# A change to a kernel

A Trainium2 kernel in raw Bass. Each change is traced through the code before it is run; then its result is given, and at the end why.

## The inputs

From the reference program:

~~~python
D_MODEL = 1024
BATCH = 1
SEQ = 256
DEPTH = 2
D_FF = 2816
GDN_HEADS = 8
GDN_DK = 128
GDN_DV = 128
GDN_CONV = 4
CHUNK = 64
CNV_CH = 1024
CNV_K = 31
W_Q = GDN_HEADS * GDN_DK
W_K = GDN_HEADS * GDN_DK
W_V = GDN_HEADS * GDN_DV
W_Z = GDN_HEADS * GDN_DV
W_BETA = GDN_HEADS
W_A = GDN_HEADS
W_GLU = 2 * CNV_CH
W_GATE = 2 * D_MODEL
SPLITS = [int(s) for s in np.cumsum([W_Q + W_K + W_V, W_Z, W_BETA, W_A, W_GLU])]
P_IN = W_Q + W_K + W_V + W_Z + W_BETA + W_A + W_GLU + W_GATE
RMS_EPS = 1e-6
LN_EPS = 1e-5
DEPTH_2 = 4
N_MIXERS = 3
N_GLA = (DEPTH_2 + 2) // 3
N_MLA = (DEPTH_2 + 1) // 3
N_CONV = DEPTH_2 // 3
ALPHA = (2 * DEPTH_2) ** 0.25
BETA = (8 * DEPTH_2) ** -0.25
PLE_DIM = 256
D_FF_2 = 4 * D_MODEL
MAX_OFFSET = 4096
GLA_HEADS = 4
GLA_DK = D_MODEL // 2 // GLA_HEADS
GLA_DV = D_MODEL // GLA_HEADS
GLA_GATE_RANK = 16
GLA_TAU = 16.0
GLA_HK = GLA_HEADS * GLA_DK
GLA_HV = GLA_HEADS * GLA_DV
GLA_IN = 2 * GLA_HK + GLA_HV + D_MODEL + GLA_GATE_RANK
MLA_V = 128
def setup_inputs(seed=0):
    out = dict(first_inputs(seed))
    for name, value in second_inputs(seed + 1).items():
        if name != "x":
            out[name + "_2"] = value
    return out
def setup_inputs(seed=0):
    import zlib
    import numpy as np
    out = dict(_drawn_inputs(seed))
    spreads = {}
    factors = {'ffn1_norm_pre': 3.005,
     'ffn1_norm_post': 4.3,
     'mix_norm_post': 3.378,
     'gdn_norm_w': 4.89,
     'cnv_pw1_b': 4.12,
     'cnv_ln_g': 4.02,
     'cnv_ln_b': 4.433,
     'cnv_b_o': 2.833,
     'ffn2_norm_pre': 5.16,
     'ffn2_norm_post': 7.564,
     'gla_b_gate_2': 8.0,
     'gla_norm_g_2': 8.0,
     'mla_q_norm_2': 8.0,
     'mla_kv_norm_2': 8.0}
    for name, (base, spread) in spreads.items():
        noise = np.random.default_rng([zlib.crc32(name.encode()), seed]).standard_normal(out[name].shape)
        drawn = base * np.exp(spread * noise) if base else spread * noise
        out[name] = __import__('jax').numpy.asarray(drawn.astype(out[name].dtype))
    for name, factor in factors.items():
        out[name] = (out[name] * factor).astype(out[name].dtype)
    return out
~~~

## The kernel

This version passes the check below. Parts that the changes do not touch are left out, as marked.

~~~python
from contextlib import ExitStack
import numpy as np
import concourse.bass as bass
from concourse import mybir
F32 = mybir.dt.float32
F32R = mybir.dt.float32r
I32 = mybir.dt.int32
ALU = mybir.AluOpType
ACT = mybir.ActivationFunctionType
AX = mybir.AxisListType
P = 128
D = 1024
SEQ = 256
NT = SEQ // P
KC = D // P
UW = 1024
# ... lines 17 to 26 left out
CH = 64
CONV1 = 4
CONVB = 31
LH, LDV = 4, 256
# ... lines 31 to 61 left out
def row_layout():
    rows = []
# ... lines 64 to 72 left out
def unit_list():
# ... lines 74 to 76 left out
    def rows(w, i, kc, col=0, width=UW):
        u.append(("R", w, i, kc, col, width))
# ... lines 79 to 100 left out
    for i, kind in enumerate(KINDS):
# ... lines 102 to 113 left out
        elif kind == "mla":
            for k in range(0, KC, 2):
                rows("mla_w_in_2", j, k, 0, 512)
            rows("mla_w_in_2", j, 0, 512, MR)
            for c in range(0, MH, 4):
                feature("mla_uq_nope", j, c * P, 2, 4)
            rows("mla_uq_rope", j, 0, 0, 512)
            for c in range(0, MH, 4):
                feature("mla_uk", j, c * P, 2, 4)
            for k in range(2):
                rows("mla_uv", j, k)
            for k in range(KC):
                rows("mla_w_out_2", j, k)
        else:
            for c in range(KC):
                feature("conv_w_in_2", j, D + c * P)
                feature("conv_w_in_2", j, 2 * D + c * P)
            for c in range(KC):
                feature("conv_w_in_2", j, c * P)
            for k in range(KC):
                rows("conv_w_out_2", j, k)
        for first in range(0, FF2_C, FF2_HALF):
            part = range(first, min(first + FF2_HALF, FF2_C))
            for c in part:
# ... lines 138 to 147 stand in the diff
    s, c = np.arange(P)[:, None], np.arange(P)[None, :]
    same = (s // CH) == (c // CH)
    mats = [s == c, same & (s <= c), same & (s < c), same, (s < CH) & (c >= 0), (s >= CH) & (c >= 0)]
    out = [m.astype(np.float32) for m in mats] + [np.full((P, P), 1.0 / D, np.float32)]
# ... lines 152 to 159 left out
def stage_list():
    s, prev = [], "x_in"
    r = 0
    for i in range(L1):
        for part in ("ffn1", "mix", "ffn2"):
            tag = f"{part}.{i}"
            s.append(("norm", tag, prev, (part, i)))
            then = f"mix.{i}" if part == "ffn1" else f"ffn1.{i + 1}" if i + 1 < L1 else None
            if part == "mix":
                s += [("glu", tag, i), ("project16", tag), ("qkv", tag, i), ("mixer", tag, i),
                      ("turn", tag + ".y", None), ("gdn_out", tag, i, r), ("project", tag + ".cnv", 4),
                      ("blend", tag),
                      ("turn", tag + ".o", None), ("project", tag + ".out", 4), ("post", tag, r + 1, 1.0, f"ffn2.{i}")]
# ... lines 173 to 175 left out
                r += 1
            prev = tag
    for i, kind in enumerate(KINDS):
# ... lines 179 to 185 stand in the diff
GROUPS = GH // GROUP
GROUP_STEPS = 10 + 2 * len(LEVELS)
MAIN_STEPS = NT * GROUPS * GROUP_STEPS
# ... lines 189 to 207 left out
class Signals:
# ... lines 209 to 211 left out
    def sem(self, name):
        if name not in self.sems:
            self.sems[name] = self.ctx.enter_context(self.nc.semaphore(name))
            self.count[name] = 0
        return self.sems[name]
    def up(self, name, *keys, by=1):
        sem = self.sem(name)
        self.count[name] += by
        for key in keys:
            self.at[name, key] = self.count[name]
        return sem, by
    def reached(self, name, key):
        return self.sem(name), self.plan[name, key] if self.plan else 1
def emit(nc, io, plan, last=None):
# ... lines 226 to 230 left out
    with ctx:
        sg = Signals(nc, ctx, plan)
        up, when = sg.up, sg.reached
        def sb(name, shape, dt=F32, stack=ctx):
            return stack.enter_context(nc.sbuf_tensor(name, shape, dt))
# ... lines 236 to 238 left out
        x = sb("x_res", [P, NT, D])
        xn = sb("xn", [P, NT, D])
# ... lines 241 to 244 left out
        row = sb("row", [P, 2, 2, D])
# ... lines 246 to 248 left out
        ff = ExitStack()
        hid_hi = sb("hid_hi_part", [P, FF2_HALF, SEQ], F32R, ff)
        hid_lo = sb("hid_lo_part", [P, FF2_HALF, SEQ], F32R, ff)
# ... lines 252 to 257 stand in the diff
        ff.close()
        m1 = ExitStack()
        qkvT = sb("qkvT", [P, 24, SEQ], F32, m1)
        zs = sb("zs", [P, NT, D], F32, m1)
        ga = sb("ga", [P, NT, D], F32, m1)
        gb = sb("gb", [P, NT, D], F32, m1)
# ... lines 264 to 271 left out
        hsq = xn[:, :, :].rearrange("p t (c s) -> p (t c) s", s=SEQ)
# ... lines 273 to 327 left out
        def acc(bank, t):
            return ps[:, bank + 2 * t:bank + 2 * t + 2, :].rearrange("p a b -> p (a b)")
# ... lines 330 to 333 left out
        w_in = [sg.sem(f"w_in{n}") for n in range(NS)]
# ... lines 335 to 345 left out
        def _(sp):
            sp.dma_start(x[:, :, :], io["x"]).then_inc(sg.sem("x_in"), 16)
            sp.dma_start(const[:, C_ID, :], io["const"][:, C_ID]).then_inc(sg.sem("ident_in"), 16)
            sp.dma_start(cols[:, :], io["cols"]).then_inc(sg.sem("cols_in"), 16)
            for s in range(NS):
                sp.dma_start(w_raw[:, s, :], io["weights"][s]).then_inc(w_in[s], 16)
            sp.dma_start(const[:, C_ID + 1:, :], io["const"][:, C_ID + 1:]).then_inc(sg.sem("const_in"), 16)
            rounds = NU // NS
            with sp.Fori(1, rounds) as r:
                for s in range(NS):
                    sp.wait_ge(sg.sem("w_lo"), r * NS + (s + 1 - NS))
                    sp.dma_start(w_raw[:, s, :], io["weights"][r * NS + s]).then_inc(w_in[s], 16)
            for n in range(rounds * NS, NU):
                sp.wait_ge(sg.sem("w_lo"), n + 1 - NS)
                sp.dma_start(w_raw[:, n % NS, :], io["weights"][n]).then_inc(w_in[n % NS], 16)
            for t in range(NT):
                sp.wait_ge(*when("x_new", ("end", t)))
                sp.dma_start(io["out"][:, t], x[:, t, :]).then_inc(sg.sem("stored"), 16)
            sp.wait_ge(sg.sem("stored"), 16 * NT)
        @block.tensor
        def _(pe):
# ... lines 367 to 369 left out
            def next_unit():
                u = used[0]
                used[0] += 1
                pe.wait_ge(sg.sem("w_lo"), u + 1)
# ... lines 374 to 392 left out
            def last_units(tag, parts):
                slots = []
                for t in range(NT):
                    for n, (hi, lo, ready) in enumerate(parts):
# ... lines 397 to 402 left out
                        if t == NT - 1:
                            last_.then_inc(*up("w_used", *([("product", tag)] if n == LAST - 1 else [])))
                    if t == 0:
                        last_.then_inc(*up("product_0", tag))
            def project(tag, bank, source=(h_hi, h_lo), ready=None, more=None):
# ... lines 408 to 424 left out
                        if t == NT - 1:
                            last_.then_inc(*up("turned", (tag, c)))
# ... lines 427 to 434 stand in the diff
                if heads_out:
                    pe.wait_ge(*when("y_raw", (tag[:-2], NT - 1, GROUPS - 1)))
                turn(tag, zs if heads_out else xn, ("y", tag))
            def ffn(tag, n, half, gated):
                chunk = 0
                for first in range(0, n, half):
                    part = range(first, min(first + half, n))
                    for c in part:
                        if chunk >= 4:
                            pe.wait_ge(*when("hid_gated" if gated else "relu", (tag, chunk - 4)))
                        s = next_unit()
                        last_ = feature_chunk(s, ps[:, chunk % 4, 0:SEQ], h_hi, h_lo, KC,
                                              ready=tag if chunk == 0 else None)
                        if gated:
                            last_.then_inc(*up("w_used"))
                            s = next_unit()
                            last_ = feature_chunk(s, ps[:, chunk % 4, SEQ:2 * SEQ], h_hi, h_lo, KC)
                        last_.then_inc(*up("w_used", ("up", tag, chunk)))
                        chunk += 1
# ... lines 454 to 502 left out
            def side(tag):
                def product(what):
                    for k in range(KC):
# ... lines 506 to 508 left out
                        last_.then_inc(*up("w_used", *([("product", f"{tag}.{what}")] if k == KC - 1 else [])))
# ... lines 510 to 513 left out
                pe.wait_ge(*when("evacuated", (tag + ".z", 1)))
                yield from product("ga")
                pe.wait_ge(*when("evacuated", (tag + ".ga", 1)))
                yield from product("gb")
                pe.wait_ge(*when("evacuated", (tag + ".gb", 1)))
# ... lines 519 to 522 left out
            def conv_mean(tag, n, src, bank):
                for t in range(NT):
                    for c in range(KC):
                        if n == 0:
                            pe.wait_ge(*when("conv", (tag, c)))
# ... lines 528 to 536 left out
            def gdn_out(tag, i, r):
                pe.wait_ge(*when("ln_center", tag))
                for k in range(KC):
# ... lines 540 to 543 left out
                    last_.then_inc(*up("w_used", *([("product", tag + ".gdn")] if k == KC - 1 else [])))
# ... lines 545 to 550 left out
            def delta(tag, i):
                before = None
                for t, g in ((t, g) for t in range(NT) for g in range(GROUPS)):
# ... lines 554 to 556 left out
                    if before is None:
                        pe.wait_ge(sg.sem("const_in"), 16)
# ... lines 559 to 643 left out
            def gla(tag, j):
                def chunk(c):
# ... lines 646 to 704 left out
                for ci in range(4):
                    t, r = ci // 2, slice((ci % 2) * CH, (ci % 2 + 1) * CH)
                    if ci == 0:
                        pe.wait_ge(*when("evacuated", (tag + ".r", 1)))
# ... lines 709 to 724 left out
            def mla(tag, j):
# ... lines 726 to 769 left out
                for k in range(2):
# ... lines 771 to 773 left out
                    last_.then_inc(*up("w_used", *([("product", tag + ".v")] if k == 1 else [])))
# ... lines 775 to 783 left out
                pe.wait_ge(*when("evacuated", (tag + ".v", 1)))
# ... lines 785 to 809 left out
                turn(tag + ".y", xn, ("y", tag + ".y"))
            def conv(tag, j):
# ... lines 812 to 818 left out
                for c in range(KC):
                    if c < 4:
                        pe.wait_ge(*when("cu", (tag, c + 4)))
                    else:
# ... lines 823 to 835 stand in the diff
                         "g": main}.get(tag.rsplit(".", 1)[1])
                more = ("gdn_read", (main, 1)) if tag.endswith("cnv") else None
                project(tag, bank, (c_hi, c_lo) if tag.endswith("cnv") else (h_hi, h_lo), ready, more)
            def nothing(*args):
                pass
# ... lines 841 to 847 stand in the diff
        @block.scalar
        def _(act):
            made, pos, owed = [0], [0], [0]
            A = nc.scalar.activation
            def weights(n):
                pos[0] += n
                while made[0] < min(pos[0] + NS, NU):
                    u, s = made[0], made[0] % NS
                    made[0] += 1
                    wd = unit_width(UNITS[u])
                    act.wait_ge(w_in[s], 16 * (u // NS + 1))
                    if u >= NS:
                        act.wait_ge(sg.sem("w_used"), u - NS + 1)
                    A(w_hi[:, s, 0:wd], w_raw[:, s, 0:wd], ACT.Copy).then_inc(*up("w_hi", u))
            def ahead(n, last):
                for k in range(n - LAST if last else n):
                    weights(1)
                owed[0] = LAST if last else 0
            def take(tag, scale=None, n=KC):
                for c in range(n):
# ... lines 868 to 870 left out
                    A(h_hi[:, c, :], src, ACT.Copy, scale=sc).then_inc(*up("h_hi", (tag, c)))
                weights(owed[0])
                owed[0] = 0
            def turn(tag, key=None):
                take(tag)
            def norm(tag, prev, key):
                if prev == "x_in":
                    for t in range(NT):
                        act.wait_ge(*when("x_new", (prev, t)))
                        A(xn[:, t, :], x[:, t, :], ACT.Square,
                          accum_out=st[:, 0, 4 + t:5 + t]).then_inc(*up("sumsq", (tag, t)))
                    weights(0)
                    act.wait_ge(sg.sem("cols_in"), 16)
                take(tag, lambda c: col(key, c))
            def product_wait(name, t):
                if t == 0:
                    act.wait_ge(*when("product_0", name))
                else:
# ... lines 889 to 897 stand in the diff
                    part = range(first, min(first + half, n))
                    for c in part:
                        act.wait_ge(*when("w_used", ("up", tag, chunk)))
                        s = chunk % 2
                        if chunk >= 2:
                            act.wait_ge(*when("hid_gated" if gated else "hid_lo", (tag, chunk - 2)))
                        if gated:
                            A(act_out[:, s, :], ps[:, chunk % 4, 0:SEQ], ACT.Silu).then_inc(*up("silu", (tag, chunk)))
                        else:
                            A(act_out[:, s, :], ps[:, chunk % 4, 0:SEQ], ACT.Relu).then_inc(*up("relu", (tag, chunk)))
                        weights(2 if gated else 1)
# ... lines 909 to 914 stand in the diff
                for t in range(NT):
                    product_wait(tag + ".out" if tag.startswith("mix") else tag, t)
                    for n in range(2):
# ... lines 918 to 923 left out
                    if then:
                        act.wait_ge(*when("x_new", (tag, t)))
                        A(xn[:, t, :], x[:, t, :], ACT.Square,
                          accum_out=st[:, 0, 4 + t:5 + t]).then_inc(*up("sumsq", (then, t)))
            def ln(tag, r):
                for t in range(NT):
# ... lines 930 to 935 stand in the diff
                    if c < 24:
                        act.wait_ge(*when("w_used", ("qkv", tag, c)))
# ... lines 938 to 940 left out
                        A(pre[:, c % 2, CONV1 - 1:], src, ACT.Copy).then_inc(*up("pre_in", (tag, c)))
                        if c >= 2:
                            act.wait_ge(*when("silu_qkv", (tag, c - 2)))
                        A(cacc[:, c % 2, :], src, ACT.Copy, scale=col(("convw", i), c * CONV1 + CONV1 - 1)).then_inc(*up("pre", (tag, c)))
# ... lines 945 to 948 left out
            def project(tag, bank):
                main, what = tag.rsplit(".", 1)
                ahead(KC, what in ("out", "cnv"))
# ... lines 952 to 959 stand in the diff
                if tag.startswith("gla"):
                    act.wait_ge(*when("w_used", ("small", tag)))
                    A(lg[:, :, :], ps[:, 4:6, 0:16], ACT.Copy).then_inc(*up("lg", tag))
# ... lines 963 to 979 left out
            def nothing(*args):
                pass
            def side(tag, i):
                def product(what, out, f):
# ... lines 984 to 988 left out
                    act.wait_ge(*when("w_used", ("product", f"{tag}.{what}")))
                    for t in range(NT):
                        A(out[:, t, :], acc(4, t), f).then_inc(*up("evacuated", (f"{tag}.{what}", t)))
# ... lines 992 to 997 left out
            def gdn_out(tag, i, r):
# ... lines 999 to 1002 left out
                for first in (0, KC // 2):
# ... lines 1004 to 1006 left out
                    for c in range(first, first + KC // 2):
                        act.wait_ge(*when("cnv_act", (tag, c)))
                        A(c_hi[:, c, :], hsq[:, c, :], ACT.Copy).then_inc(*up("h_hi", (tag + ".c", c)))
                    weights(2)
            def delta(tag, i):
                for t, g in ((t, g) for t in range(NT) for g in range(GROUPS)):
# ... lines 1013 to 1029 left out
                    for n, w in enumerate((0, 1, 4, 5)):
                        act.wait_ge(*when("turned", ("hm", key, n)))
                        A(W[w][:, :, :], heads_in(n), ACT.Copy).then_inc(*up("hm", (key, n)))
# ... lines 1033 to 1037 left out
                    for n in range(1, len(LEVELS)):
                        act.wait_ge(*when("mt", (key, n)))
                        A(W[6][:, :, :], heads_in(0), ACT.Copy).then_inc(*up("x_out", (key, n)))
# ... lines 1041 to 1043 left out
                    A(W[0][:, :, :], heads_in(0), ACT.Copy).then_inc(*up("u_out", key))
                    act.wait_ge(*when("wT", key))
                    A(W[4][:, :, :], heads_in(1), ACT.Copy).then_inc(*up("wT_out", key))
# ... lines 1047 to 1056 left out
            def gla(tag, j):
                def chunk(c):
# ... lines 1059 to 1063 left out
                def side():
                    for what, out, f in (("v", lv, ACT.Copy), ("r", lr, ACT.Silu)):
# ... lines 1066 to 1070 left out
                        act.wait_ge(*when("w_used", ("product", f"{tag}.{what}")))
                        for t in range(NT):
                            A(out[:, t, :], acc(4, t), f).then_inc(*up("evacuated", (f"{tag}.{what}", t)))
# ... lines 1074 to 1079 left out
                A(lgT[0:16, :], ps[0:16, 6, 0:SEQ], ACT.Copy).then_inc(*up("lgT_out", tag))
# ... lines 1081 to 1106 left out
                for t in range(NT):
                    act.wait_ge(*when("lkdT", (tag, t)))
                    A(lkd[:, t], ps[:, 2 + t, :].rearrange("p (h k) -> p h k", k=P), ACT.Copy).then_inc(*up("lkd_out", (tag, t)))
                for t in range(NT):
                    act.wait_ge(*when("lo", (tag, 2 * t + 1)))
                    A(xn[:, t, :], acc(4, t), ACT.Square).then_inc(*up("out_square", (tag, t)))
                take(tag + ".y")
            def mla(tag, j):
# ... lines 1115 to 1120 left out
                for t in range(NT):
                    A(mc[:, t, :], ps[:, 4 + t, :], ACT.Copy).then_inc(*up("mc_out", (tag, t)))
# ... lines 1123 to 1126 left out
                A(mkr[:, :, MR:], ps[:, 6, 0:P].rearrange("p (t n) -> p t n", t=NT), ACT.Copy).then_inc(*up("mkr_out", tag))
                take(tag + ".c", lambda c: col(("qnorm", 0), c) if c < 2 else col(("kvnorm", 0), c - 2), 4)
                for n in range(2):
                    for c in range(MH):
# ... lines 1131 to 1133 left out
                        A(out, ps[:, g % 4, 0:SEQ], ACT.Copy).then_inc(*up("mT", (tag, g)))
                        if c % 4 == 3:
                            weights(1)
                    if n == 0:
                        weights(1)
                        act.wait_ge(*when("w_used", ("mqr", tag)))
                        for t in range(NT):
                            A(mqr[:, t, :], ps[:, 4 + t, :], ACT.Copy).then_inc(*up("mqr_out", (tag, t)))
                weights(2)
                act.wait_ge(*when("w_used", ("product", tag + ".v")))
                for t in range(NT):
                    A(mv[:, t, :], acc(4, t), ACT.Copy).then_inc(*up("evacuated", (tag + ".v", t)))
                act.wait_ge(*when("turned", (tag + ".r", 0)))
                A(mqrT[:, :, :], acc(0, 0).rearrange("p (c t) -> p c t", t=SEQ), ACT.Copy).then_inc(*up("rT_out", "half"))
                A(mkrT[:, :], ps[:, 2, 0:SEQ], ACT.Copy).then_inc(*up("rT_out", tag))
                for t in range(NT):
# ... lines 1150 to 1153 left out
                    A(mpT[:, :, :, :], ps[:, 4:8, :].rearrange("p b (h k q) -> p (b h) k q", h=2, k=NT), ACT.Copy).then_inc(*up("mpT_out", (tag, t)))
                take(tag + ".y")
            def conv(tag, j):
                for c in range(KC):
# ... lines 1158 to 1160 left out
                    A(ctmp[:, c % 2, :], ps[:, c % 4, 0:SEQ], ACT.Copy).then_inc(*up("ctmp", (tag, c)))
                    weights(2)
                for c in range(KC):
                    weights(1)
                act.wait_ge(*when("w_used", ("cb", tag, KC - 1)))
# ... lines 1166 to 1176 stand in the diff
        @block.vector
        def _(dve):
            made, pos, owed, steps, taps = [0], [0], [0], [0], [None]
            V = nc.vector
            def link(ins):
                steps[0] += 1
                ins.then_inc(*up("v_step", steps[0]))
                dve.wait_ge(sg.sem("v_step"), steps[0])
            def weights(n):
                pos[0] += n
                while made[0] < min(pos[0] + NS, NU):
                    u, s = made[0], made[0] % NS
                    made[0] += 1
                    wd = unit_width(UNITS[u])
                    dve.wait_ge(*when("w_hi", u))
                    V.tensor_tensor(w_lo[:, s, 0:wd], w_raw[:, s, 0:wd], w_hi[:, s, 0:wd].bitcast(F32), ALU.subtract).then_inc(*up("w_lo", u))
            def ahead(n, last):
                for k in range(n - LAST if last else n):
                    weights(1)
                owed[0] = LAST if last else 0
# ... lines 1197 to 1213 left out
            def product_wait(name, t):
                if t == 0:
                    dve.wait_ge(*when("product_0", name))
                else:
                    dve.wait_ge(*when("w_used", ("product", name)))
            def norm_mean(tag, t):
                dve.wait_ge(*when("sumsq", (tag, t)))
                V.tensor_scalar(st[:, 1, 4 + t:5 + t], st[:, 0, 4 + t:5 + t], 1.0 / D, RMS_EPS, ALU.mult,
                                ALU.add).then_inc(*up("mean", (tag, t)))
            def normed(tag, t):
                dve.wait_ge(*when("root", (tag, t)))
                V.tensor_scalar(xn[:, t, :], x[:, t, :], st[:, 1, 4 + t:5 + t], None,
                                ALU.mult).then_inc(*up("xn", (tag, t)))
            def norm(tag, prev, key):
                if prev == "x_in":
                    for t in range(NT):
                        norm_mean(tag, t)
                        normed(tag, t)
                    weights(0)
                    dve.wait_ge(sg.sem("cols_in"), 16)
# ... lines 1234 to 1242 stand in the diff
                    part = range(first, min(first + half, n))
                    for j, c in enumerate(part):
                        s = chunk % 2
                        if gated:
                            dve.wait_ge(*when("silu", (tag, chunk)))
                            V.tensor_tensor(hid[:, s, :], act_out[:, s, :], ps[:, chunk % 4, SEQ:2 * SEQ], ALU.mult).then_inc(*up("hid_gated", (tag, chunk)))
                        weights(2 if gated else 1)
                        dve.wait_ge(*when("hid_gated" if gated else "hid_square", (tag, chunk)))
# ... lines 1251 to 1256 stand in the diff
                weight = row[:, r % 2, 0, :]
                k = 1.0 / D / factor ** 2
                def scaled(t):
                    product_wait(tag + ".out" if tag.startswith("mix") else tag, t)
                    V.tensor_tensor(xn[:, t, BANK:], ps[:, 5 + 2 * t, :], weight[:, BANK:],
                                    ALU.mult).then_inc(*up("scaled", (tag, t, 1)))
                    dve.wait_ge(*when("sumsq", (tag + ".p", t, 0)))
                    V.tensor_tensor(xn[:, t, 0:BANK], ps[:, 4 + 2 * t, :], weight[:, 0:BANK],
# ... lines 1265 to 1270 left out
                def added(t):
                    dve.wait_ge(*when("root", (tag + ".p", t)))
                    V.scalar_tensor_tensor(x[:, t, :], xn[:, t, :], st[:, 1, t:t + 1], x[:, t, :], ALU.mult,
                                           ALU.add).then_inc(*up("x_new", (tag, t), ("row", r), ("end", t)))
# ... lines 1275 to 1286 left out
            def ln(tag, r):
                dve.wait_ge(*when(f"row_in{r % 2}", r))
                for t in range(NT):
                    product_wait(tag if tag.startswith("mlp") else tag + ".out", t)
                    link(V.scalar_tensor_tensor(x[:, t, :], x[:, t, :], ALPHA, acc(4, t), ALU.mult, ALU.add,
                                                accum_out=st[:, 3, t:t + 1]))
                    less = st[:, 3, 8 + t:9 + t]
                    V.tensor_scalar(less, st[:, 3, t:t + 1], -1.0 / D, None,
                                    ALU.mult).then_inc(*up("less_mean", (tag, t)))
                    dve.wait_ge(*when("less_mean", (tag, t)))
                    V.scalar_tensor_tensor(xn[:, t, :], x[:, t, :], less, row[:, r % 2, 0, :], ALU.add,
                                           ALU.mult).then_inc(*up("scaled", (tag, t)))
                    dve.wait_ge(*when("sumsq", (tag, t)))
                    V.tensor_scalar(st[:, 1, t:t + 1], st[:, 0, t:t + 1], 1.0 / D, LN_EPS, ALU.mult,
                                    ALU.add).then_inc(*up("mean", (tag, t)))
# ... lines 1302 to 1307 stand in the diff
                    dve.wait_ge(*when("pre", (tag, c)))
                    for k in range(CONV1 - 2, -1, -1):
                        ins = V.scalar_tensor_tensor(cacc[:, c % 2, :], pre[:, c % 2, k:k + SEQ],
# ... lines 1311 to 1319 left out
            def project(tag, bank):
                ahead(KC, tag.rsplit(".", 1)[1] in ("out", "cnv"))
            def project16(tag):
                weights(1)
                if tag.startswith("gla"):
# ... lines 1325 to 1347 left out
            def conv_taps(tag, i):
                for first in range(0, KC, 4):
                    dve.wait_ge(*when("glu", (tag, first + 3)))
                    for k in range(CONVB):
                        for c in range(first, first + 4):
# ... lines 1353 to 1356 left out
                            else:
                                dve.wait_ge(*when("conv", ("tap", tag, c, k - 1)))
                                ins = V.scalar_tensor_tensor(hc[:, c, :], glu[:, c, k:k + SEQ], w, hc[:, c, :],
                                                             ALU.mult, ALU.add)
                            ins.then_inc(*up("conv", ("tap", tag, c, k), *([(tag, c)] if k == CONVB - 1 else [])))
                        yield
            def side(tag):
# ... lines 1364 to 1376 left out
                V.tensor_tensor(hc[:, :, :], hc[:, :, :], over(ps[:, 5, 0:SEQ], KC),
                                ALU.subtract).then_inc(*up("ln_center", tag))
                yield
            def gdn_out(tag, i, r):
                def channels(first):
                    for c in range(first, first + KC // 2):
                        dve.wait_ge(*when("h_hi", (tag + ".c", c)))
                        V.tensor_tensor(c_lo[:, c, :], hsq[:, c, :], c_hi[:, c, :].bitcast(F32),
                                        ALU.subtract).then_inc(*up("h_lo", (tag + ".c", c)))
# ... lines 1386 to 1395 left out
                dve.wait_ge(*when("w_used", ("product", tag + ".gdn")))
                for t in range(NT):
                    V.tensor_tensor(ga[:, t, :], ga[:, t, :], acc(4, t), ALU.mult).then_inc(*up("gdn_read", (tag, t)))
# ... lines 1399 to 1407 left out
            def delta(tag, i):
                TT_ = V.tensor_tensor
                dve.wait_ge(sg.sem("const_in"), 16)
                rows = [0]
# ... lines 1412 to 1415 left out
                for t, g in ((t, g) for t in range(NT) for g in range(GROUPS)):
# ... lines 1417 to 1421 left out
                    if g == 0:
# ... lines 1423 to 1425 left out
                        TT_(sums[:, 32:40], sums[:, 8:16], sums[:, 0:8], ALU.subtract).then_inc(*up("kdiff", (tag, t)))
# ... lines 1427 to 1433 left out
                    for h in range(GROUP):
                        V.tensor_scalar(W[2][:, h, :], heads_in(3)[:, h, :], sums[:, g * GROUP + h:g * GROUP + h + 1], 0.0,
                                        ALU.subtract, ALU.min).then_inc(*up("dif_min", key))
# ... lines 1437 to 1538 left out
            def gla(tag, j):
# ... lines 1540 to 1553 left out
                def distance(n):
                    b = LEVELS[n - 1]
                    L = LT[:, :, :].rearrange("p h (c b) -> p (h c) b", b=2 * b)
                    o = ld[:, :, :].rearrange("p h (c b) -> p (h c) b", b=2 * b)
                    mid = L[:, :, b - 1:b].to_broadcast([P, LH * SEQ // (2 * b), 2 * b])
                    V.tensor_tensor(o, L, mid, ALU.subtract).then_inc(*up("ld", (tag, n)))
# ... lines 1560 to 1590 left out
                L = LT[:, :, :].rearrange("p h (c b) -> p (h c) b", b=CH)
                o = ld[:, :, :].rearrange("p h (c b) -> p (h c) b", b=CH)
                end = L[:, :, CH - 1:CH].to_broadcast([P, LH * 4, CH])
                V.tensor_tensor(o, end, L, ALU.subtract).then_inc(*up("ld", (tag, "k")))
                dve.wait_ge(*when("le", (tag, "k")))
                V.tensor_tensor(lke[:, :, :], lkT[:, :, :], ld[:, :, :], ALU.mult).then_inc(*up("lkd", tag))
                for t in range(NT):
                    for ci in (2 * t, 2 * t + 1):
# ... lines 1599 to 1601 left out
                        if ci == 0:
                            dve.wait_ge(*when("lend", tag))
                            V.tensor_copy(lst[:, :, :].rearrange("p h v -> p (h v)"), acc(0, 0)).then_inc(*up("lst", (tag, ci)))
                        else:
                            for h in range(LH):
                                V.scalar_tensor_tensor(lst[:, h, :], lst[:, h, :], lend[:, h, ci:ci + 1], acc(0, 0)[:, h * LDV:(h + 1) * LDV], ALU.mult, ALU.add).then_inc(*up("lst", (tag, ci)))
# ... lines 1608 to 1616 left out
                    V.tensor_tensor(xn[:, t, :], xn[:, t, :], lr[:, t, :], ALU.mult).then_inc(*up("y", (tag + ".y", t)))
                take(tag + ".y")
            def mla(tag, j):
# ... lines 1620 to 1680 left out
            def conv(tag, j):
# ... lines 1682 to 1695 left out
                    dve.wait_ge(*when("w_used", ("cb", tag, c)))
                    V.tensor_tensor(cz[:, c, :], cz[:, c, :], ps[:, c % 4, 0:SEQ], ALU.mult).then_inc(*up("cbz", (tag, c)))
                    weights(1)
# ... lines 1699 to 1717 stand in the diff
        @block.gpsimd
        def _(pool):
            loaded = [0]
            def rows_in(r):
                if r >= len(ROWS):
                    return
                if r >= 2:
                    pool.wait_ge(*when("bias_gated" if ROWS[r - 2][0][0] == "cnv_b_o" else "x_new", ("row", r - 2)))
                n = len(ROWS[r])
                pool.dma_start(row[:, r % 2, 0:n, :], io["rows"][r:r + 1, 0:n, :].to_broadcast([P, n, D])).then_inc(*up(f"row_in{r % 2}", r, by=16))
# ... lines 1728 to 1732 left out
            def norm(tag, prev, key):
                if prev == "x_in":
# ... lines 1735 to 1746 left out
            def glu_(tag, i):
                pool.wait_ge(*when("x_new", (f"ffn1.{i}", 1)))
# ... lines 1749 to 1757 left out
            def mixer(tag, i):
                for _ in delta(tag, i):
                    pass
# ... lines 1761 to 1763 left out
            def gla(tag, j):
                n = int(tag.split(".")[1])
                pool.wait_ge(*when("x_new", (f"ffn2.{L1 - 1}" if n == 0 else f"ple.{n - 1}", 1)))
# ... lines 1767 to 1770 left out
            def mla(tag, j):
                pool.wait_ge(*when("x_new", ("ple.0", 1)))
                pool.dma_start(posi[:, :], io["positions"]).then_inc(*up("mla_in", tag, by=16))
                pool.dma_start(invf[:, :], io["inv_freq"]).then_inc(*up("mla_in", tag, by=16))
# ... lines 1775 to 1782 stand in the diff
            rows_in(0)
            rows_in(1)
            table = dict(norm=norm, post=post, ln=ln, glu=glu_, mixer=mixer, gdn_out=gdn_out, gla=gla,
                         mla=mla, turn_x=turn_x)
            for name, *args in STAGES:
                table.get(name, nothing)(*args)
        memory = dict(sg.at)
# ... lines 1790 to 1794 left out
def unit_width(u):
# ... lines 1796 to 1798 left out
    k_all = K_OF.get(w, D) // P
    return min(k_all - a, UW // n) * n
K_OF = {"mla_uq_rope": 256, "mla_uv": 256, "ple_w_proj_2": 256, "ffn1_w_out": FF1, "ffn2_w_out": FF1,
        "mlp_w2_2": 4 * D}
def pack(inputs):
# ... lines 1804 to 1812 left out
    for n, (kind, name, i, a, b, c) in enumerate(units):
# ... lines 1814 to 1818 left out
        else:
            k = min(src.shape[0] // P - a, UW // c)
            rows = src[a * P:(a + k) * P, b:b + c].reshape(k, P, c)
# ... lines 1822 to 1829 left out
    rows = np.zeros((len(places), 2, D), np.float32)
# ... lines 1831 to 1866 left out
~~~

## The check

Each version is built for the chip and then run in the instruction-level simulator with its race detector on. The run must end, and the outputs must be finite and agree with the reference within bounds. A version can fail by a data race, a semaphore race, a deadlock, NaN or inf, wrong values, a read of memory that it has not written, or a refusal by the build. The simulator fills memory that was never written with NaN and refuses most reads of bytes that still belong to an earlier tile.

## Change 1, to the kernel above

~~~diff
--- before.py
+++ after.py
@@ -138,10 +138,10 @@
                 feature("mlp_w1_2", i, c * P)
             for c in part:
                 rows("mlp_w2_2", i, c)
+        for k in range(2):
+            rows("ple_w_proj_2", i, k)
         for k in range(KC):
             rows("ple_w_gate_2", i, k)
-        for k in range(2):
-            rows("ple_w_proj_2", i, k)
     return u
 C_ID, C_INC, C_STRICT, C_SAME, C_IND0, C_IND1, C_MEAN, C_LVL, C_SYM, N_CONST = 0, 1, 2, 3, 4, 5, 6, 7, 13, 19
 def constants():
@@ -179,7 +179,7 @@
         tag = f"{kind}.{i}"
         s += [("turn_x", tag, prev), (kind, tag, i // 3), ("project", tag + ".out", 4), ("ln", tag, r),
               ("turn_x", f"mlp.{i}", tag), ("ffn", f"mlp.{i}", FF2_C, FF2_HALF, False), ("ln", f"mlp.{i}", r + 1),
-              ("turn_x", f"ple.{i}", f"mlp.{i}"), ("project", f"ple.{i}.g", 4), ("ple", f"ple.{i}", i)]
+              ("ple_product", f"ple.{i}"), ("turn_x", f"ple.{i}", f"mlp.{i}"), ("project", f"ple.{i}.g", 4), ("ple", f"ple.{i}", i)]
         prev, r = f"ple.{i}", r + 2
     return s
 GROUP = 4
@@ -252,6 +252,7 @@
         act_out = sb("act_out", [P, 2, SEQ], F32, ff)
         hid = sb("hid", [P, 2, SEQ], F32, ff)
         ple_g = sb("ple_g", [P, NT, D], F32, ff)
+        ple_y = sb("ple_y", [P, NT, D], F32, ff)
         ple_p = sb("ple_p", [P, 2, SEQ], F32, ff)
         ple_hi = sb("ple_hi_part", [P, 2, SEQ], F32R, ff)
         ple_lo = sb("ple_lo_part", [P, 2, SEQ], F32R, ff)
@@ -427,8 +428,8 @@
             def norm(tag, prev, key):
                 turn(tag, xn, ("xn", tag))
             def turn_x(tag, prev):
-                if prev.startswith("ple"):
-                    pe.wait_ge(*when("x_new", (prev, 1)))
+                if tag.startswith("ple"):
+                    pe.wait_ge(*when("evacuated", (tag, 1)))
                 turn(tag, x, ("x_new", prev))
             def turn_y(tag, key):
                 heads_out = tag.startswith("mix") and tag.endswith(".y")
@@ -823,13 +824,15 @@
                         pe.wait_ge(*when("cbz", (tag, c - 4)))
                     s = next_unit()
                     feature_chunk(s, ps[:, c % 4, 0:SEQ], h_hi, h_lo, KC).then_inc(*up("w_used", ("cb", tag, c)))
-            def ple(tag, i):
+            def ple_product(tag):
                 pe.wait_ge(*when("ple_lo", tag))
                 for k in range(2):
                     s = next_unit()
                     last_ = row_chunk(s, lambda t, n: ps[:, 2 * t + n, :], ple_hi[:, k, :], ple_lo[:, k, :],
                                       0, k == 0, k == 1)
                     last_.then_inc(*up("w_used", *([("product", tag)] if k == 1 else [])))
+            def ple(tag, i):
+                pass
             def project_(tag, bank):
                 main = tag.rsplit(".", 1)[0]
                 ready = {"out": main + (".o" if main.startswith("mix") else ".y"), "cnv": main + ".c",
@@ -841,7 +844,7 @@
             pe.wait_ge(sg.sem("ident_in"), 16)
             table = dict(norm=norm, turn_x=turn_x, turn=turn_y, ffn=ffn, post=post, ln=ln, qkv=qkv, project=project_,
                          project16=project16, glu=glu_, mixer=mixer, gdn_out=gdn_out, blend=blend,
-                         gla=gla, mla=mla, conv=conv, ple=ple)
+                         gla=gla, mla=mla, conv=conv, ple=ple, ple_product=ple_product)
             for name, *args in STAGES:
                 table[name](*args)
             sg.at["units"] = used[0]
@@ -889,9 +892,6 @@
                     act.wait_ge(*when("w_used", ("product", name)))
             def turn_x(tag, prev):
                 take(tag)
-                if tag.startswith("ple"):
-                    act.wait_ge(*when("ple_in", tag))
-                    A(ple_hi[:, :, :], ple_p[:, :, :], ACT.Copy).then_inc(*up("ple_hi", tag))
             def ffn(tag, n, half, gated):
                 chunk = 0
                 for first in range(0, n, half):
@@ -909,6 +909,10 @@
                         if not gated:
                             act.wait_ge(*when("relu", (tag, chunk)))
                             A(hid[:, s, :], act_out[:, s, :], ACT.Square).then_inc(*up("hid_square", (tag, chunk)))
+                        if chunk == 4 and not gated:
+                            ple_tag = tag.replace("mlp", "ple")
+                            act.wait_ge(*when("ple_in", ple_tag))
+                            A(ple_hi[:, :, :], ple_p[:, :, :], ACT.Copy).then_inc(*up("ple_hi", ple_tag))
                         chunk += 1
                     ahead(len(part), part[-1] == n - 1)
             def post(tag, r, factor, then):
@@ -930,6 +934,9 @@
                     act.wait_ge(*when("less_mean", (tag, t)))
                     A(ple_g[:, t, :], x[:, t, :], ACT.Square, bias=st[:, 3, 8 + t:9 + t],
                       accum_out=st[:, 0, t:t + 1]).then_inc(*up("sumsq", (tag, t)))
+                    if t == 0 and tag.startswith("mlp"):
+                        weights(1)
+                        owed[0] -= 1
             def qkv(tag, i):
                 act.wait_ge(*when("glu", (tag, KC - 1)))
                 for c in range(25):
@@ -952,8 +959,8 @@
                 out, f = {"z": (zs, ACT.Silu), "ga": (ga, ACT.Sigmoid), "gb": (gb, ACT.Sigmoid),
                           "v": (lv, ACT.Copy), "r": (lr, ACT.Silu), "g": (ple_g, ACT.Sigmoid)}.get(what, (None, None))
                 if out is not None:
-                    act.wait_ge(*when("w_used", ("product", tag)))
                     for t in range(NT):
+                        product_wait(tag, t)
                         A(out[:, t, :], acc(bank, t), f).then_inc(*up("evacuated", (tag, t)))
             def project16(tag):
                 weights(1)
@@ -1166,11 +1173,15 @@
                 for c in range(KC):
                     act.wait_ge(*when("cbz", (tag, c)))
                     A(h_hi[:, c, :], cz[:, c, :], ACT.Copy).then_inc(*up("h_hi", (tag + ".y", c)))
-            def ple(tag, i):
-                weights(2)
+            def ple_product(tag):
+                weights(owed[0])
+                owed[0] = 2
+                act.wait_ge(*when("w_used", ("product", tag)))
+                for t in range(NT):
+                    A(ple_y[:, t, :], acc(0, t), ACT.Copy).then_inc(*up("evacuated", (tag, t)))
             table = dict(norm=norm, turn_x=turn_x, turn=turn, ffn=ffn, post=post, ln=ln, qkv=qkv, project=project,
                          project16=project16, glu=glu_, mixer=mixer, gdn_out=gdn_out, blend=nothing,
-                         gla=gla, mla=mla, conv=conv, ple=ple)
+                         gla=gla, mla=mla, conv=conv, ple=nothing, ple_product=ple_product)
             for name, *args in STAGES:
                 table[name](*args)
             weights(0)
@@ -1234,9 +1245,6 @@
                 take(tag, lambda c: col(key, c))
             def turn_x(tag, prev):
                 take(tag)
-                if tag.startswith("ple"):
-                    dve.wait_ge(*when("ple_hi", tag))
-                    V.tensor_tensor(ple_lo[:, :, :], ple_p[:, :, :], ple_hi[:, :, :].bitcast(F32), ALU.subtract).then_inc(*up("ple_lo", tag))
             def ffn(tag, n, half, gated):
                 chunk = 0
                 for first in range(0, n, half):
@@ -1251,6 +1259,11 @@
                         V.tensor_copy(hid_hi[:, j, :], hid[:, s, :]).then_inc(*up("hid_hi", (tag, chunk)))
                         dve.wait_ge(*when("hid_hi", (tag, chunk)))
                         V.tensor_tensor(hid_lo[:, j, :], hid[:, s, :], hid_hi[:, j, :].bitcast(F32), ALU.subtract).then_inc(*up("hid_lo", (tag, chunk)))
+                        if chunk == 4 and not gated:
+                            ple_tag = tag.replace("mlp", "ple")
+                            dve.wait_ge(*when("ple_hi", ple_tag))
+                            V.tensor_tensor(ple_lo[:, :, :], ple_p[:, :, :], ple_hi[:, :, :].bitcast(F32),
+                                            ALU.subtract).then_inc(*up("ple_lo", ple_tag))
                         chunk += 1
                     ahead(len(part), part[-1] == n - 1)
             def post(tag, r, factor, then):
@@ -1302,6 +1315,9 @@
                     dve.wait_ge(*when("root", (tag, t)))
                     V.scalar_tensor_tensor(x[:, t, :], xn[:, t, :], st[:, 1, t:t + 1], row[:, r % 2, 1, :], ALU.mult,
                                            ALU.add).then_inc(*up("x_new", (tag, t), ("row", r), ("end", t)))
+                    if t == 0 and tag.startswith("mlp"):
+                        weights(1)
+                        owed[0] -= 1
             def qkv(tag, i):
                 link(V.memset(pre[:, :, 0:CONV1 - 1], 0.0))
                 for c in range(24):
@@ -1699,19 +1715,20 @@
                 for c in range(KC):
                     dve.wait_ge(*when("h_hi", (tag + ".y", c)))
                     V.tensor_tensor(h_lo[:, c, :], cz[:, c, :], h_hi[:, c, :].bitcast(F32), ALU.subtract).then_inc(*up("h_lo", (tag + ".y", c)))
+            def ple_product(tag):
+                weights(owed[0])
+                owed[0] = 2
             def ple(tag, i):
-                weights(2)
-                dve.wait_ge(*when("w_used", ("product", tag)))
-                dve.wait_ge(*when("evacuated", (tag + ".g", 1)))
-                for t in range(NT):
-                    link(V.tensor_tensor(xn[:, t, :], ple_g[:, t, :], acc(0, t), ALU.mult))
-                    V.tensor_tensor(x[:, t, :], x[:, t, :], xn[:, t, :], ALU.add).then_inc(*up("x_new", (tag, t), ("end", t)))
-            dve.wait_ge(sg.sem("x_in"), 16)
+                for t in range(NT):
+                    dve.wait_ge(*when("evacuated", (tag + ".g", t)))
+                    link(V.tensor_tensor(xn[:, t, :], ple_g[:, t, :], ple_y[:, t, :], ALU.mult))
+                    V.tensor_tensor(x[:, t, :], x[:, t, :], xn[:, t, :],
+                                    ALU.add).then_inc(*up("x_new", (tag, t), ("end", t)))
             for t in range(NT):
                 V.memset(neghalf[:, t * 8:(t + 1) * 8], -0.5).then_inc(*up("x_new", ("x_in", t)))
             table = dict(norm=norm, turn_x=turn_x, turn=turn, ffn=ffn, post=post, ln=ln, qkv=qkv, project=project,
                          project16=project16, glu=glu_, mixer=mixer, gdn_out=gdn_out, blend=blend,
-                         gla=gla, mla=mla, conv=conv, ple=ple)
+                         gla=gla, mla=mla, conv=conv, ple=ple, ple_product=ple_product)
             for name, *args in STAGES:
                 table[name](*args)
             weights(0)
@@ -1775,8 +1792,9 @@
                 pool.dma_start(mask[:, :, :], io["mask"]).then_inc(*up("mla_in", tag, by=16))
                 root(tag + ".c", 4)
             def turn_x(tag, prev):
-                if tag.startswith("ple"):
+                if tag.startswith("mlp"):
                     i = int(tag.split(".")[1])
+                    tag = f"ple.{i}"
                     pool.dma_start(ple_p[:, :, :], io["p"][i]).then_inc(*up("ple_in", tag, by=16))
             def nothing(*args):
                 pass
~~~

### Trace

1. The hunks in order.
 - `unit_list`: the two `ple_w_proj_2` units move ahead of the `ple_w_gate_2` units.
 - `stage_list`: a stage `ple_product` is added before `turn_x` of `ple.i`.
 - Buffers: `ple_y`, [128, 2, 1024] fp32, 8192 bytes per partition, in the `ff` stack.
 - PE `turn_x`: the wait on `x_new` of the previous `ple` is replaced, for a `ple` tag, by `evacuated (tag, 1)`.
 - PE `ple` becomes `ple_product` over PSUM banks 0 to 3, with an empty `ple` and a new table entry.
 - ACT: the `ple_hi` copy moves from `turn_x` to chunk 4 of the ungated `ffn`; `ln` makes one weight unit early; `project` waits by `product_wait`; `ple_product` copies `acc(0, t)` to `ple_y`.
 - DVE: `ple_lo` moves to chunk 4; `ln` likewise; `ple` reads `ple_y`; the line `dve.wait_ge(sg.sem("x_in"), 16)` is removed from the start of the program.
 - Pool: the `ple_p` load moves to `turn_x` of `mlp.i`.

2. Unit order. The consumer order is now two product units in `ple_product`, then eight gate units in `project` `ple.i.g`. `unit_list` gives projection, then gate. PE counts through `next_unit`, so the order matches. The shapes of the units do not change.

3. Weight making on ACT and DVE. The mlp `ffn` ends with `ahead(len(part), True)`, which leaves `owed[0] = LAST`. `ln` at t = 0 makes one and lowers it to LAST - 1. `ple_product` makes the remaining LAST - 1 and sets `owed[0] = 2`; `take` for `turn_x` of `ple.i` then makes the 2. The sum is LAST + 2 on both engines, where the old code made LAST in `take` and 2 in `ple`. The totals agree.

4. Does the early unit in `ln` block? `weights(1)` on ACT waits `w_used` at u - NS + 1. It comes after the t = 0 Square, and PE's uses of the mlp units do not depend on `ln`. DVE places its unit after the t = 0 `x_new`, whose `root` depends on an ACT Square issued before ACT's unit. No cycle shows.

5. `ple_p` and its halves. Pool issues the load at `turn_x` of `mlp.i`; ACT waits `ple_in` under `ple_tag = tag.replace("mlp", "ple")`, which gives `ple.i`, the same name that Pool uses. DVE waits `ple_hi`, and PE waits `ple_lo` under `ple.i`. Chunk 4 exists in the mlp, since FF2 has 32 chunks of 128. Could the load overwrite the previous layer's `ple_p` before its readers finish? Pool comes to it after the next mixer's `ln`, whose work on `x` follows the previous `ple`. Its exact waits in Pool are left out, but the data chain through that mixer is long.

6. PSUM banks 0 to 3 in `ple_product`. The earlier readers are ACT's Relu reads of banks `chunk % 4`. PE's last `mlp_w2_2` products need `hid_lo` of every chunk, and `hid_lo` follows `hid_square`, which follows `relu`. PE issues `ple_product` after those products, so the reads have ended. `ln` reads `acc(4, t)`, banks 4 to 7, which are disjoint. The next writer is the `turn` of `ple.i`; its wait on `evacuated (ple.i, 1)` is incremented by ACT's second copy. The copies go in t order on one engine, so both are covered.

7. `ple_y`: written by ACT under `evacuated (ple.i, t)`, read by DVE in `ple`. DVE waits `evacuated (ple.i.g, t)`, a later increment of the same semaphore from the same engine. The counting value is higher, so the copy to `ple_y` has completed. The product into `xn` is two SBUF inputs at partition 0, and `link` waits for it before the add. Legal.

8. `product_wait(tag, t)` for `ple.i.g` needs `product_0` under that name. It is incremented in `last_units`; whether `project` calls that for `.g` lies in lines left out. That cannot be decided here. The full size of the `ff` stack is also left out, so the 8192 bytes cannot be totalled.

9. The dropped `x_new` wait in PE `turn_x` for a tag after a `ple`: `turn(tag, x, ("x_new", prev))` is given the same key as its ready signal. How it waits per tile is in lines left out, so this stays open rather than closed.

10. The start of the program. SP issues `sp.dma_start(x[:, :, :], io["x"]).then_inc(sg.sem("x_in"), 16)`, a transfer of 128 x 2 x 1024 x 4 = 1 MiB. DVE used to hold on `x_in` at 16 and only then issue the two memsets with `then_inc(*up("x_new", ("x_in", t)))`; so `x_new` under `("x_in", t)` stood for the landed load. Is the wait kept elsewhere in the new text? The minus line `dve.wait_ge(sg.sem("x_in"), 16)` has no plus line; the added `ple` body ends with the add and the memset loop follows directly. The hunk's counts, 19 old and 20 new lines, agree with that reading.

11. First trip. DVE's first instruction is `V.memset(neghalf[:, 0:8], -0.5)`, eight elements, with no preceding wait. It raises `x_new` to 1, and the second memset raises it to 2. ACT's first stage is `norm` of `ffn1.0` with `prev == "x_in"`: `act.wait_ge(*when("x_new", (prev, t)))` passes at 1, then `A(xn[:, 0, :], x[:, 0, :], ACT.Square, ...)` reads `x`. Does another wait stand between? `weights(0)`, which waits on `w_in`, comes only after both Squares, and so does the `cols_in` wait. ACT's table and stage loop show no `x_in` wait. DVE's `normed` reads `x` behind `root`, itself derived from ACT's Square, so it adds no ordering.

12. Timing. The Trainium skill, on DMA, gives a fixed cost of about 2 µs plus bytes over roughly 436 GB/s, and says only the full 16 on the completion semaphore means that the data landed. A 1 MiB load takes several microseconds; the memset takes a fraction of one. ACT therefore reads `x` while the DMA is still to write it, and no semaphore orders the pair.

13. Weighing. The removed `x_in` wait is met at the first stage, on every schedule: the write of `x` by the DMA and the read by ACT's Square are unordered. The bytes read would also be unwritten NaN, so a NaN or a never-written read is a second form of the same fault; with the race detector on, the unordered pair is the likeliest first report. The open points of steps 8 and 9 rank below. Forecast: a data race on `x_res`.

Verdict before the run: it fails with a data race (chance of passing: 3 in 100).

### Result

The version read memory that it had not written, or went out of bounds.

~~~text
RuntimeError: Attempt to read data for sbuf tensor x_res (id: 9) accessed memory that's uninitialized
~~~

## Trying a fix

Steps 10 and 11 found it: with the `x_in` wait removed, `x_new` rises before the load lands, so ACT's first Square reads `x`. That is the uninitialized `x_res` (id: 9). The repair restores the wait before the memsets, whose increments again stand for the load on every engine.

~~~diff
--- before.py
+++ after.py
@@ -1725,4 +1725,5 @@
                     V.tensor_tensor(x[:, t, :], x[:, t, :], xn[:, t, :],
                                     ALU.add).then_inc(*up("x_new", (tag, t), ("end", t)))
+            dve.wait_ge(sg.sem("x_in"), 16)
             for t in range(NT):
                 V.memset(neghalf[:, t * 8:(t + 1) * 8], -0.5).then_inc(*up("x_new", ("x_in", t)))
~~~

Both `x_new` increments again follow the full 16 of `x_in`, so ACT's Square reads landed data. The wait adds no increment, buffer or cycle. The build reached the simulator, so the keys and the space for `ple_y` exist. The remaining risk is a second fault that the first one hid: the dropped PE wait of step 9, or the earlier `ple_p` load over mixer memory. The printed dependency chains appear to cover both, so passing is likely. Chance of passing: 86 in 100.

The patched version passed the check.

The pass confirms the cause: with only the `x_in` wait restored, nothing unwritten is read, and the patched version was not run on a chip. The patch cures the fault: it takes back only the removal of the wait and keeps the rest of the change. The forecast's "The printed dependency chains appear to cover both" is partly a guess: the waits inside `turn` and Pool's `ln` are in left-out lines. That run tested the other hunks together, not one by one.

## Why change 1 failed

The deciding rule is that memory may not be read before it has been written; it comes from the stated check, and the missing order comes from the code. Before the change, DVE's one wait vouched for the load to ACT: both `x_new` increments under `("x_in", t)` came after it.

A chip would be harmed too. The Trainium skill's DMA page says that only the full 16 on the completion semaphore means all the data has landed, so without that wait ACT can square whatever SBUF holds (not run).

The trace in hindsight. Steps 10 to 12 found the cause. The wrong step is 13, in its forecast alone: it rightly names the unwritten read as "a second form of the same fault", but then ranks a data race as "the likeliest first report". It assumed without checking that the race detector speaks first.

Its own facts pointed the other way. The printed message shows that the Square met bytes of `x_res` that had not been written yet. How the race detector would have reported the pair is not shown.

The other steps name no second fault. Steps 8 and 9 leave questions open; the patched version carries the same lines and passed the check. The handover of `ple_y` and banks 0 to 3 in steps 6 and 7 stands there too.

To carry over. When a rewritten block ends beside program start-up code, check that each wait on an input DMA's semaphore survives or that another wait gives the same order, above all where one engine's wait vouches for the load to others through a second semaphore. If the first reader runs before the load lands on a buffer's first use, count a never-written read among the likely first reports, and do not assume that a race is reported before it.
